# A change to a kernel

A Trainium2 kernel in Tile for eight cores. Each change is traced through the code before it is run; then its result is given, and at the end why.

## The inputs

From the reference program:

~~~python
D_MODEL = 1024
BATCH = 1
SEQ = 256
DEPTH = 1
HEAD_DIM = 64
N_HEADS_A = 8
WIDTH_A = N_HEADS_A * HEAD_DIM
KV_RANK = 128
N_IDX_HEADS = 4
IDX_DIM = 64
INDEX_TOPK = 256
N_HEADS_B = 8
WIDTH_B = N_HEADS_B * HEAD_DIM
Q_BLOCK = 128
N_BUCKETS = 32
MAX_DISTANCE = 128
N_EXPERTS = 32
TOP_K = 4
D_EXPERT = 1024
SWIGLU_LIMIT = 7.0
SWIGLU_ALPHA = 1.702
MOE_BLOCK = 256
LN_EPS = 1e-5
RMS_EPS = 1e-6
DN_ALPHA = (2 * DEPTH) ** 0.25
DN_BETA = (8 * DEPTH) ** -0.25
COL_SPLITS = (WIDTH_A, KV_RANK, N_IDX_HEADS * IDX_DIM, IDX_DIM, N_IDX_HEADS,
              WIDTH_B, WIDTH_B, WIDTH_B, D_MODEL, D_MODEL)
N_COLS = sum(COL_SPLITS)
kernel_name = "hybrid_dsa_stickbreak_moe_deepnorm"
_drawn_inputs = setup_float32
def setup_float32(seed: int = 0) -> dict:
    key = jax.random.key(0)
    ks = jax.random.split(key, 24)
    L, D, E, F = DEPTH, D_MODEL, N_EXPERTS, D_EXPERT
    def nrm(k, shape, s):
        return jax.random.normal(k, shape, jnp.float32) * s
    col_scale = jnp.concatenate([
        jnp.ones((sum(COL_SPLITS[:7]),), jnp.float32),
        jnp.full((WIDTH_B,), DN_BETA, jnp.float32),
        jnp.ones((2 * D,), jnp.float32)])
    return {
        "x": nrm(ks[0], (BATCH, SEQ, D), 1.0),
        "c": nrm(ks[1], (BATCH, D), 1.0),
        "rel_bias": nrm(ks[2], (N_BUCKETS, N_HEADS_A), 0.5),
        "w_ada": nrm(ks[3], (L, D, 6 * D), 0.5 * D ** -0.5),
        "b_ada": nrm(ks[4], (L, 6 * D), 0.01),
        "w_in": nrm(ks[5], (L, D, N_COLS), D ** -0.5) * col_scale,
        "g_kv": 1.0 + nrm(ks[6], (L, KV_RANK), 0.02),
        "w_uk": nrm(ks[7], (L, KV_RANK, N_HEADS_A, HEAD_DIM), KV_RANK ** -0.5),
        "w_uv": nrm(ks[8], (L, KV_RANK, N_HEADS_A, HEAD_DIM), KV_RANK ** -0.5 * DN_BETA),
        "w_a_out": nrm(ks[9], (L, WIDTH_A, D), WIDTH_A ** -0.5 * DN_BETA),
        "w_b_out": nrm(ks[10], (L, WIDTH_B, D), WIDTH_B ** -0.5 * DN_BETA),
        "w_o": nrm(ks[11], (L, D, D), D ** -0.5 * DN_BETA),
        "ln1_g": 1.0 + nrm(ks[12], (L, D), 0.02),
        "ln1_b": nrm(ks[13], (L, D), 0.01),
        "w_router": nrm(ks[14], (L, D, E), D ** -0.5),
        "b_router": nrm(ks[15], (L, E), 0.01),
        "w_gu": nrm(ks[16], (L, E, D, 2 * F), D ** -0.5),
        "b_gu": nrm(ks[17], (L, E, 2 * F), 0.01),
        "w_dn": nrm(ks[18], (L, E, F, D), F ** -0.5 * DN_BETA),
        "b_dn": nrm(ks[19], (L, E, D), 0.01),
        "ln2_g": 1.0 + nrm(ks[20], (L, D), 0.02),
        "ln2_b": nrm(ks[21], (L, D), 0.01),
    }
def setup_float32(seed=0):
    import zlib
    import numpy as np
    out = dict(_drawn_inputs(seed))
    spreads = {}
    factors = {'rel_bias': 8.0,
     'b_ada': 8.0,
     'g_kv': 8.0,
     'w_uk': 6.267,
     'w_uv': 4.103,
     'w_a_out': 4.181,
     'ln1_g': 22.683,
     'ln1_b': 42.523,
     'b_router': 200.0,
     'b_gu': 200.0,
     'b_dn': 200.0,
     'ln2_g': 26.686,
     'ln2_b': 48.755,
     'w_b_out': 8.0,
     'w_router': 3.055,
     'w_gu': 4.088,
     'w_dn': 3.631}
    for name, (base, spread) in spreads.items():
        noise = np.random.default_rng([zlib.crc32(name.encode()), seed]).standard_normal(out[name].shape)
        drawn = base * np.exp(spread * noise) if base else spread * noise
        out[name] = __import__('jax').numpy.asarray(drawn.astype(out[name].dtype))
    for name, factor in factors.items():
        out[name] = (out[name] * factor).astype(out[name].dtype)
    return out
def setup_inputs():
    return {k: jnp.asarray(v).astype(jnp.bfloat16) for k, v in setup_float32(0).items()}
~~~

## The kernel

This version passes the check below. Parts that the changes do not touch are left out, as marked.

~~~python
import concourse.bass as bass
import concourse.tile as tile
from concourse import mybir
from concourse.kernels.custom_comms.mesh import (
    tile_mesh_allgather_device,
    tile_mesh_alltoall_device,
)
BF = mybir.dt.bfloat16
F32 = mybir.dt.float32
I32 = mybir.dt.int32
ACT = mybir.ActivationFunctionType
ALU = mybir.AluOpType
AX = mybir.AxisListType
RG = [list(range(8))]
EIGHT = ("core_a", "core_b", "hbm")
ALPHA = 2.0 ** 0.25
BIG = 1e30
REPL = -3e38
BSTART = [0, 1, 2, 3, 4, 5, 6, 7, 8, 9, 10, 11, 12, 13, 14, 15, 16, 19, 21, 24,
          27, 31, 35, 40, 46, 52, 59, 67, 77, 87, 99, 113]
def input_shard_spec():
    return {
# ... lines 23 to 35 left out
def kernel(tc, ins, outs):
    nc = tc.nc
    V, S, G, T = nc.vector, nc.scalar, nc.gpsimd, nc.tensor
    sp_pid = nc.sync.partition_id()
    def mm(out, lhsT, rhs, start, stop, **kw):
        return T.matmul(out, lhsT, rhs, start=start, stop=stop, **kw)
    import contextlib
    es = contextlib.ExitStack()
    with es:
        cst = es.enter_context(tc.sbuf_pool(name="cst", bufs=1))
        big = es.enter_context(tc.sbuf_pool(name="big", bufs=1))
        ph1 = contextlib.ExitStack()
        pools = {"ps": ph1.enter_context(tc.psum_pool(name="psp", bufs=8))}
        def bank(dtype=F32):
            n = 512 if dtype == F32 else 1024
            return pools["ps"].tile([128, n], dtype, tag="bank", name="bank")
        p1 = ph1.enter_context(tc.sbuf_pool(name="p1", bufs=1))
        U = 16384
        OFF = {"wada": 3 * U, "xr": 3 * U + 12288, "xn": 4 * U, "hf": 4 * U + 8192, "win": 5 * U,
# ... lines 55 to 57 left out
        for i, nm in enumerate(("ki", "qi0", "qi1", "qa", "ck")):
            for j, suf in enumerate("fhl"):
                OFF[nm + suf] = 7 * U + 6144 + 2048 * i + (0, 1024, 1536)[j]
        def pt(shape, dtype, name):
            if name in OFF:
                return big.tile(shape, dtype, name=name, offset=OFF[name])
            return p1.tile(shape, dtype, name=name)
# ... lines 65 to 77 left out
        for dst, base, w in ((452, 1988, 64), (516, 0, 64), (580, 964, 64), (644, 1476, 64),
                             (708, 2500, 128), (836, 3524, 128)):
            nc.sync.dma_start(out=win[:, :, dst:dst + w],
                              in_=isrc[:, :, bass.ds(sp_pid * w + base, w)])
        gkv = cst.tile([128, 1], BF, name="gkv")
        nc.scalar.dma_start(out=gkv[:], in_=ins["g_kv"][0].rearrange("(p o) -> p o", o=1))
        wuk = cst.tile([128, 64], BF, name="wuk")
        nc.scalar.dma_start(out=wuk[:], in_=ins["w_uk"][0, :, 0, :])
        wuv = cst.tile([128, 64], BF, name="wuv")
        nc.scalar.dma_start(out=wuv[:], in_=ins["w_uv"][0, :, 0, :])
        rb = cst.tile([1, 32], BF, name="rb")
# ... lines 89 to 94 left out
        xs = cst.tile([128, 256], BF, name="xs")
        xsrc = ins["x"][0].rearrange("t (q c) -> q t c", q=4)
        for q in range(4):
            nc.sync.dma_start(out=xs[32 * q:32 * q + 32, :], in_=xsrc[q, bass.ds(sp_pid * 32, 32), :])
        lnp = cst.tile([16, 256], BF, name="lnp")
        for v, nm in enumerate(("ln1_g", "ln1_b", "ln2_g", "ln2_b")):
            nc.scalar.dma_start(out=lnp[4 * v:4 * v + 4, :], in_=ins[nm][0].rearrange("(q c) -> q c", q=4))
        wr = cst.tile([128, 8, 32], BF, name="wr")
        nc.scalar.dma_start(out=wr[:], in_=ins["w_router"][0].rearrange("(k p) e -> p k e", p=128))
        brt = cst.tile([1, 32], BF, name="brt")
        nc.scalar.dma_start(out=brt[:], in_=ins["b_router"][:, :])
        bpk = cst.tile([128, 512], BF, name="bpk")
        V.memset(bpk[:], 0.0)
        V.memset(bpk[32:33, :], 1.0)
        nc.scalar.dma_start(out=bpk[0:16, :], in_=ins["b_gu"][0].rearrange("e (a f) -> (e a) f", f=512))
        nc.scalar.dma_start(out=bpk[16:24, :], in_=ins["b_dn"][0].rearrange("e (a f) -> (e a) f", f=512))
        wg, wd = [], []
        wq = []
        def wload(out, in_):
            d = nc.sync.dma_start(out=out, in_=in_)
            if len(wq) >= 3:
                tc.add_manual_dep(d.ins, wq[-3].ins.name,
                                  mybir.DependencyInfo(mybir.DependencyClass.Sync, mybir.DependencyReason.DATA),
                                  reason="bounded outstanding weight bytes")
            wq.append(d)
        def load_gu(e, h):
            u = 3 * e + h
            g = big.tile([128, 4, 2048], BF, name=f"wg{e}_{h}", offset=(u % 9) * U)
            gs = ins["w_gu"][0, e].rearrange("(k p) f -> p k f", p=128)
            for k in range(4):
                wload(g[:, k], gs[:, 4 * h + k])
            wg.append(g)
        def load_dn(e):
            u = 3 * e + 2
            d = big.tile([128, 8, 1024], BF, name=f"wd{e}", offset=(u % 9) * U)
            dsrc = ins["w_dn"][0, e].rearrange("(k p) f -> p k f", p=128)
            for k in range(4):
                wload(d[:, 2 * k:2 * k + 2], dsrc[:, 2 * k:2 * k + 2])
            wd.append(d)
        load_gu(0, 0)
        load_gu(0, 1)
        load_dn(0)
        def sel(t, shape_pat, base, cm, cmp, fill, src):
            G.affine_select(out=t, in_=src, pattern=shape_pat, compare_op=cmp, fill=fill,
                            base=base, channel_multiplier=cm)
        onef = cst.tile([128, 128], F32, name="onef")
        G.memset(onef[:], 1.0)
        oneb = cst.tile([128, 128], BF, name="oneb")
        G.memset(oneb[:], 1.0)
        zerob = cst.tile([128, 128], BF, name="zerob")
        G.memset(zerob[:], 0.0)
        idf = cst.tile([128, 128], F32, name="idf")
        sel(idf[:], [[-1, 128]], 0, 1, ALU.is_equal, 0.0, onef[:])
        idb = cst.tile([128, 128], BF, name="idb")
        sel(idb[:], [[-1, 128]], 0, 1, ALU.is_equal, 0.0, oneb[:])
        antib = pt([128, 128], BF, name="antib")
        sel(antib[:], [[1, 128]], -127, 1, ALU.is_equal, 0.0, oneb[:])
        mone = cst.tile([128, 128], BF, name="mone")
        G.memset(mone[:], -1.0)
        ltri = cst.tile([128, 128], BF, name="ltri")
        sel(ltri[:], [[-1, 128]], 0, 1, ALU.is_ge, 0.0, mone[:])
        mbd = cst.tile([128, 128], BF, name="mbd")
        sel(mbd[:], [[1, 128]], -1, -1, ALU.is_ge, -BIG, zerob[:])
        cmask = pt([128, 2, 256], F32, name="cmask")
        G.memset(cmask[:], 0.0)
        for i in range(2):
            sel(cmask[:, i, :], [[-1, 256]], 128 * i, 1, ALU.is_ge, -BIG, cmask[:, i, :])
        esel = pt([16, 4, 4, 32], BF, name="esel")
        G.memset(esel[:], 1.0)
        sel(esel[:], [[-4, 4], [-1, 4], [0, 32]], 0, 1, ALU.is_equal, 0.0, esel[:])
        e32 = pt([32, 4, 2, 4, 32], F32, name="e32")
        G.memset(e32[:], 1.0)
        for v in range(4):
            sel(e32[:, v], [[-1, 2], [-2, 4], [0, 32]], -8 * v, 1, ALU.is_equal, 0.0, e32[:, v])
        gavg = cst.tile([128, 4, 32], F32, name="gavg")
        G.memset(gavg[:], 0.0)
        for dq in range(-3, 4):
            sel(gavg[:], [[-32, 4], [-1, 32]], -32 * dq, 1, ALU.not_equal, 0.25, gavg[:])
        blk1 = cst.tile([128, 4, 32], BF, name="blk1")
        G.memset(blk1[:], 1.0)
        sel(blk1[:], [[-32, 4], [0, 32]], 0, 1, ALU.is_ge, 0.0, blk1[:])
        sel(blk1[:], [[32, 4], [0, 32]], 31, -1, ALU.is_ge, 0.0, blk1[:])
        btri = cst.tile([128, 4, 32], BF, name="btri")
        sel(btri[:], [[32, 4], [1, 32]], -1, -1, ALU.is_ge, 0.0, blk1[:])
        iot_i = pt([128, 256], I32, name="iot_i")
        G.iota(iot_i[:], pattern=[[1, 256]], base=1, channel_multiplier=0)
        iot = cst.tile([128, 256], BF, name="iot")
        G.tensor_copy(out=iot[:], in_=iot_i[:])
        selb = cst.tile([128, 24, 64], BF, name="selb")
        G.memset(selb[:], 1.0)
        sel(selb[:], [[-1, 24], [0, 64]], 0, 1, ALU.is_equal, 0.0, selb[:])
        for e in range(4):
            V.memset(selb[32:33, 4 * e + 2:4 * e + 4, :], 1.0)
        V.tensor_scalar(out=selb[0:32, 16:24, :], in0=selb[0:32, 16:24, :], scalar1=2.0, scalar2=None, op0=ALU.mult)
        slot_i = cst.tile([128, 4], I32, name="slot_i")
        slotp = cst.tile([128, 4], F32, name="slotp")
        for g in range(2):
            G.iota(slot_i[64 * g:64 * g + 64, :], pattern=[[64, 4]], base=1, channel_multiplier=1)
        G.tensor_copy(out=slotp[:], in_=slot_i[:])
        trow = pt([1, 384], BF, name="trow")
        G.memset(trow[:], -BIG)
        for b in range(32):
            lo = BSTART[b]
            hi = BSTART[b + 1] if b < 31 else 256
            V.tensor_copy(out=trow[0:1, 256 - hi:256 - lo],
                          in_=rb[0:1, b:b + 1].to_broadcast([1, hi - lo]))
        tdram = nc.dram_tensor("tdram", [1, 384], BF)
        nc.scalar.dma_start(out=tdram[:, :], in_=trow[:])
        toep = pt([128, 256], BF, name="toep")
        nc.scalar.dma_start(out=toep[:], in_=bass.AP(tdram, 0, [[1, 128], [1, 256]]))
        mhalf = cst.tile([128, 2], F32, name="mhalf")
        G.memset(mhalf[:], -0.5)
        def rsqrt(out, in_, scale, eps):
            V.tensor_scalar(out=out, in0=in_, scalar1=scale, scalar2=eps, op0=ALU.mult, op1=ALU.add)
            G.tensor_tensor(out=out, in0=out, in1=mhalf[:, 0:out.shape[-1]], op=ALU.pow)
        cps = bank(BF)
        T.transpose(cps[:, 0:8], crow[:], idb[0:8, 0:8])
        th = pt([128, 8], F32, name="th")
        S.activation(th[:], cps[:, 0:8], ACT.Tanh, scale=0.5)
        cond2 = pt([128, 8], F32, name="cond2")
        V.scalar_tensor_tensor(out=cond2[:], in0=th[:], scalar=1.0, in1=cps[:, 0:8], op0=ALU.add, op1=ALU.mult)
        chl = pt([128, 8, 2], BF, name="chl")
        V.tensor_copy(out=chl[:, :, 0], in_=cond2[:])
        V.tensor_tensor(out=chl[:, :, 1], in0=cond2[:], in1=chl[:, :, 0], op=ALU.subtract)
# ... lines 219 to 229 left out
        mtmp = pt([128, 6], F32, name="mtmp")
        V.tensor_scalar(out=mtmp[:], in0=mv[:, :, 1], scalar1=0.5, scalar2=None, op0=ALU.mult)
        V.scalar_tensor_tensor(out=mloc[:], in0=mv[:, :, 0], scalar=0.5, in1=mtmp[:], op0=ALU.mult, op1=ALU.add)
        M = cst.tile([128, 8, 6], F32, name="M")
        tile_mesh_allgather_device(tc, M[:], mloc[:], "R p f -> S p R f", replica_groups=RG)
        Mf = M[:].rearrange("p r j -> p (r j)")
        sc1p = cst.tile([128, 8], F32, name="sc1p")
        V.tensor_scalar(out=sc1p[:], in0=Mf[:, 8:16], scalar1=1.0, scalar2=None, op0=ALU.add)
        hps = [bank() for _ in range(4)]
        def ln_stats(dst_mr, src_aps, npool, nm):
            st = npool.tile([128, len(src_aps), 6], F32, name=nm + "st")
            for j, a in enumerate(src_aps):
                V.bn_stats(out=st[:, j, :], in_=a)
            V.bn_aggr(out=dst_mr, in_=st[:].rearrange("p a b -> p (a b)"))
# ... lines 244 to 257 left out
        for k in range(8):
            src = hps[k // 2][:, (k % 2) * 256:(k % 2) * 256 + 256]
            S.activation(hf[:, k, :], src, ACT.Identity, bias=Mf[:, k:k + 1], scale=sc1p[:, k:k + 1])
            V.tensor_scalar(out=hT[:, k, :], in0=src, scalar1=sc1p[:, k:k + 1], scalar2=Mf[:, k:k + 1],
                            op0=ALU.mult, op1=ALU.add)
            G.tensor_tensor(out=hL[:, k, :], in0=hf[:, k, :], in1=hT[:, k, :], op=ALU.subtract)
        load_gu(1, 0)
        def projT(out, c0, w, lo):
            for k in range(8):
                mm(out, win[:, k, c0:c0 + w], hT[:, k, :], k == 0, k == 7 and not lo)
            if lo:
                for k in range(8):
                    mm(out, win[:, k, c0:c0 + w], hL[:, k, :], False, k == 7)
        def hilo(src, rows, nm, scale=None, shape=None):
            f = pt(shape, F32, name=nm + "f")
            h = pt(shape, BF, name=nm + "h")
            l = pt(shape, BF, name=nm + "l")
            if scale is None:
                S.activation(f[rows], src, ACT.Identity)
                V.tensor_copy(out=h[rows], in_=src)
            else:
                S.activation(f[rows], src, ACT.Identity, scale=scale)
                V.tensor_scalar(out=h[rows], in0=src, scalar1=scale, scalar2=None, op0=ALU.mult)
            G.tensor_tensor(out=l[rows], in0=f[rows], in1=h[rows], op=ALU.subtract)
            return h, l
        ALLP = slice(0, 128)
        rps = bank()
        rowv = rps[:, 0:392].rearrange("p (i c) -> p i c", i=2)
        for i in range(2):
            for (src, lo) in ((hT, False), (hL, True)):
                for k in range(8):
                    lt = src[:, k, 128 * i:128 * i + 128]
# ... lines 290 to 295 left out
        V.tensor_copy(out=widx[:], in_=rowv[:, :, 128:132])
        vb = pt([128, 2, 64], BF, name="vb")
        V.tensor_copy(out=vb[:], in_=rowv[:, :, 132:196])
# ... lines 299 to 350 left out
        V.tensor_copy(out=gkf[:], in_=gkv[:])
# ... lines 352 to 371 left out
        V.tensor_copy(out=va[:], in_=vap[:, 0:128].rearrange("p (i d) -> p i d", i=2))
# ... lines 373 to 390 left out
        V.scalar_tensor_tensor(out=spm[:], in0=zp[:, 0:384], scalar=0.0, in1=za[:], op0=ALU.max, op1=ALU.add)
# ... lines 392 to 398 left out
        aT = pt([128, 384], BF, name="aT")
# ... lines 400 to 422 left out
        T.transpose(ptp[:, 128:256], pn[:, 1, 0:128], idb[:])
        T.transpose(ptp[:, 256:384], pn[:, 1, 128:256], idb[:])
        pT = pt([128, 384], BF, name="pT")
        V.tensor_copy(out=pT[:], in_=ptp[:, 0:384])
        mm(ops[0:64, 0:256], va[:, 0, :], pT[:, 0:256], True, False)
        mm(ops[0:64, 128:256], va[:, 1, :], pT[:, 256:384], False, True)
        oT = pt([128, 256], BF, name="oT")
        S.activation(oT[:], ops[:, 0:256], ACT.Copy)
        O = pt([128, 8, 256], BF, name="O")
        tile_mesh_allgather_device(tc, O[:], oT[:], "R p f -> S p R f", replica_groups=RG)
# ... lines 433 to 442 left out
        mT = pt([128, 256], BF, name="mT")
        V.scalar_tensor_tensor(out=ma[:], in0=tg[:, 0:256], scalar=1.0, in1=aps[:, 0:256], op0=ALU.add, op1=ALU.mult)
        V.scalar_tensor_tensor(out=mb[:], in0=tg[:, 256:512], scalar=1.0, in1=bps[:, 0:256], op0=ALU.add, op1=ALU.mult)
        V.tensor_tensor(out=mT[:], in0=ma[:], in1=mb[:], op=ALU.add)
        yl = pt([128, 8, 256], BF, name="yl")
        for s2 in range(4):
            yp = bank()
            for s in (2 * s2, 2 * s2 + 1):
                for q in range(4):
                    mm(yp[32 * q:32 * q + 32, (s % 2) * 256:(s % 2) * 256 + 256], mT[:, 32 * s:32 * s + 32],
                       wo[:, 256 * q:256 * q + 256], True, True, tile_position=(0, 32 * q))
            dst = yl[:, 2 * s2:2 * s2 + 2, :].rearrange("p a c -> p (a c)")
            if s2 % 2:
                V.tensor_scalar(out=dst, in0=yp[:], scalar1=0.5, scalar2=None, op0=ALU.mult)
            else:
                S.activation(dst, yp[:], ACT.Copy, scale=0.5)
        Y = pt([128, 8, 256], BF, name="Y")
        tile_mesh_alltoall_device(tc, Y[:], yl[:], "R p S f -> S p R f", replica_groups=RG)
        MB = pt([128, 3, 256], F32, name="MB")
        MG = cst.tile([128, 256], F32, name="MG")
# ... lines 463 to 465 left out
        V.tensor_copy(out=mrow[:], in_=mrp[0:32, 0:128])
        for v in range(4):
            bp = bank()
            for c2 in range(2):
                mm(bp[:, 128 * c2:128 * c2 + 128], e32[:, v, c2].rearrange("k q t -> k (q t)"), mrow[:], True, True)
            if v == 2:
                S.activation(MB[:, v, :], bp[:, 0:256], ACT.Copy, bias=1.0)
            elif v == 3:
                S.activation(MG[:], bp[:, 0:256], ACT.Copy, scale=0.5)
            else:
                S.activation(MB[:, v, :], bp[:, 0:256], ACT.Copy)
        LA = pt([128, 2, 256], F32, name="LA")
        LC = cst.tile([128, 2, 256], F32, name="LC")
        for v in range(4):
            bp = bank()
            mm(bp[:, 0:256], esel[:, v].rearrange("k q t -> k (q t)"), lnp[:], True, True)
            S.activation((LA if v < 2 else LC)[:, v % 2, :], bp[:, 0:256], ACT.Copy)
        def ln_core(dst, src, nm):
            st = cst.tile([128, 6], F32, name=nm + "s")
            mq = cst.tile([128, 2], F32, name=nm + "m")
            V.bn_stats(out=st[:], in_=src)
            V.bn_aggr(out=mq[:], in_=st[:])
            V.scalar_tensor_tensor(out=mq[:, 1:2], in0=mq[:, 0:1], scalar=mq[:, 0:1], in1=mq[:, 1:2],
                                   op0=ALU.mult, op1=ALU.add)
            gp = bank()
            mm(gp[:, 0:2], gavg[:].rearrange("p q t -> p (q t)"), mq[:], True, True)
            mg = cst.tile([128, 2], F32, name=nm + "g")
            V.tensor_copy(out=mg[:], in_=gp[:, 0:2])
            rs = cst.tile([128, 1], F32, name=nm + "r")
            V.scalar_tensor_tensor(out=rs[:], in0=mg[:, 0:1], scalar=mg[:, 0:1], in1=mg[:, 1:2],
                                   op0=ALU.mult, op1=ALU.subtract)
            rsqrt(rs[:], rs[:], -1.0, 1e-5)
            V.tensor_scalar(out=dst, in0=src, scalar1=mg[:, 0:1], scalar2=rs[:], op0=ALU.subtract, op1=ALU.mult)
        def residual(Yt, gate, res, dst, nm):
            yp = bank()
            for r in range(8):
                mm(yp[:, 0:256], idb[:], Yt[:, r, :], r == 0, r == 7)
            V.tensor_tensor(out=dst, in0=yp[:, 0:256], in1=gate, op=ALU.mult)
            V.scalar_tensor_tensor(out=dst, in0=res, scalar=ALPHA, in1=dst, op0=ALU.mult, op1=ALU.add)
        z1 = cst.tile([128, 256], F32, name="z1")
        x1 = cst.tile([128, 256], F32, name="x1")
        residual(Y, MB[:, 0, :], xs[:], z1[:], "r1")
        load_dn(2)
        ln_core(x1[:], z1[:], "l1")
        V.tensor_tensor(out=x1[:], in0=x1[:], in1=LA[:, 0, :], op=ALU.mult)
        V.tensor_tensor(out=x1[:], in0=x1[:], in1=LA[:, 1, :], op=ALU.add)
        ln_core(z1[:], x1[:], "l2")
        h2 = cst.tile([128, 256], BF, name="h2")
        V.tensor_tensor(out=z1[:], in0=z1[:], in1=MB[:, 2, :], op=ALU.mult)
        V.tensor_tensor(out=h2[:], in0=z1[:], in1=MB[:, 1, :], op=ALU.add)
        H = cst.tile([128, 8, 256], BF, name="H")
        tile_mesh_allgather_device(tc, H[:], h2[:], "R p f -> S p R f", replica_groups=RG)
        htp = bank(BF)
        for c2 in range(2):
            T.transpose(htp[:, 128 * c2:128 * c2 + 128], h2[:, 128 * c2:128 * c2 + 128], idb[:])
        h2T = cst.tile([128, 2, 128], BF, name="h2T")
        V.tensor_copy(out=h2T[:], in_=htp[:, 0:256].rearrange("p (c t) -> p c t", c=2))
        rp = bank()
        for q in range(4):
            for c2 in range(2):
                for g in range(4):
                    mm(rp[32 * g:32 * g + 32, 0:32], h2T[:, c2, 32 * q:32 * q + 32], wr[:, 2 * q + c2, :],
                       q == 0 and c2 == 0, False, tile_position=(0, 32 * g))
        mm(rp[:, 0:32], oneb[0:1, 0:128], brt[:], False, True)
        lg = cst.tile([128, 32], F32, name="lg")
        V.tensor_copy(out=lg[:], in_=rp[:, 0:32])
        t8 = cst.tile([128, 8], F32, name="t8")
        V.max(out=t8[:], in_=lg[:])
        nm0 = cst.tile([128, 1], F32, name="nm0")
        V.tensor_scalar(out=nm0[:], in0=t8[:, 0:1], scalar1=-1.0, scalar2=None, op0=ALU.mult)
        V.memset(t8[:, 4:8], 3e38)
        lw = cst.tile([128, 32], F32, name="lw")
        V.match_replace(out=lw[:], in_to_replace=t8[:], in_values=lg[:], imm_value=REPL)
        ge = cst.tile([128, 32], F32, name="ge")
        S.activation(ge[:], lg[:], ACT.Exp, bias=nm0[:])
        gsum = cst.tile([128, 1], F32, name="gsum")
        V.scalar_tensor_tensor(out=ge[:], in0=lw[:], scalar=-2e38, in1=ge[:], op0=ALU.is_lt, op1=ALU.mult,
                               accum_out=gsum[:])
        V.reciprocal(out=gsum[:], in_=gsum[:])
        gt = cst.tile([128, 8, 4], F32, name="gt")
        V.tensor_scalar(out=gt[:].rearrange("p s e -> p (s e)"), in0=ge[:], scalar1=gsum[:], scalar2=None, op0=ALU.mult)
        GR = cst.tile([128, 8, 4], F32, name="GR")
        tile_mesh_alltoall_device(tc, GR[:], gt[:], "R p S f -> S p R f", replica_groups=RG)
        ph1.close()
        p2 = es.enter_context(tc.sbuf_pool(name="p2", bufs=1))
        p3 = es.enter_context(tc.sbuf_pool(name="p3", bufs=2))
        pacc = es.enter_context(tc.psum_pool(name="pacc", bufs=1))
        acc = [pacc.tile([128, 512], F32, name=f"acc{j}") for j in range(4)]
        pools["ps"] = es.enter_context(tc.psum_pool(name="psw", bufs=4))
        mk = cst.tile([128, 8, 4], BF, name="mk")
        V.tensor_scalar(out=mk[:], in0=GR[:], scalar1=0.0, scalar2=None, op0=ALU.is_gt)
        cum = cst.tile([128, 9, 4], BF, name="cum")
        V.memset(cum[:, 0, :], 0.0)
        for r in range(8):
            V.tensor_tensor(out=cum[:, r + 1, :], in0=cum[:, r, :], in1=mk[:, r, :], op=ALU.add)
        pp = bank()
        mm(pp[:, 0:32], btri[:].rearrange("p q t -> p (q t)"), mk[:].rearrange("p r e -> p (r e)"), True, False)
        mm(pp[:, 0:32], blk1[:].rearrange("p q t -> p (q t)"), cum[:, 0:8, :].rearrange("p r e -> p (r e)"), False, True)
        mm(pp[:, 32:36], blk1[:].rearrange("p q t -> p (q t)"), cum[:, 8, :], True, True)
        pos1 = cst.tile([128, 8, 4], F32, name="pos1")
        V.scalar_tensor_tensor(out=pos1[:], in0=pp[:, 0:32].rearrange("p (r e) -> p r e", r=8), scalar=1.0, in1=mk[:],
                               op0=ALU.add, op1=ALU.mult)
        cntf = cst.tile([128, 5], F32, name="cntf")
        V.tensor_copy(out=cntf[:, 0:4], in_=pp[:, 32:36])
        V.tensor_reduce(out=cntf[:, 4:5], in_=cntf[:, 1:4], axis=AX.X, op=ALU.max)
        cnt = cst.tile([128, 5], I32, name="cnt")
        V.tensor_copy(out=cnt[:], in_=cntf[:])
        def gather(Sel, X, ncol):
            xp = [bank() for _ in range(4)]
            for c2 in range(2):
                for r in range(8):
                    for q in range(4):
                        rows = slice(32 * q, 32 * q + 32)
                        mm(xp[q][:, ncol * c2:ncol * c2 + ncol], H[rows, r, 128 * c2:128 * c2 + 128], Sel[rows, r, 0:ncol],
                           r == 0, r == 7, tile_position=(32 * q, 0))
            for q in range(4):
                src = xp[q][:, 0:2 * ncol].rearrange("p (c n) -> p c n", c=2)
                if q % 2:
                    V.tensor_copy(out=X[:, 2 * q:2 * q + 2, :], in_=src)
                else:
                    S.activation(X[:, 2 * q:2 * q + 2, :], src, ACT.Copy)
        def selmat(Sel, e, b):
            V.tensor_tensor(out=Sel, in0=pos1[:, :, e:e + 1].to_broadcast([128, 8, 64]),
                            in1=iot[:, 64 * b:64 * b + 64].unsqueeze(1).to_broadcast([128, 8, 64]), op=ALU.is_equal)
        def gate_up(e, X):
            gp, up = bank(), bank()
            for k in range(8):
                for base, dst in ((0, gp), (1024, up)):
                    for g in range(2):
                        c = base + 512 * g
                        mm(dst[64 * g:64 * g + 64, :], X[:, k, :], wg[2 * e + k // 4][:, k % 4, c:c + 512],
                           k == 0, False, tile_position=(0, 64 * g))
            for piece, dst in ((0, gp), (2, up)):
                for g in range(2):
                    mm(dst[64 * g:64 * g + 64, :], selb[:, 4 * e + piece + g, :], bpk[:], False, True,
                       tile_position=(0, 64 * g))
            am = p3.tile([128, 512], F32, tag="am", name="am", bufs=1)
            tt = p3.tile([128, 512], F32, tag="tt", name="tt", bufs=1)
            uu = p3.tile([128, 512], F32, tag="uu", name="uu", bufs=1)
            act = p3.tile([128, 512], BF, tag="act", name="act")
            V.tensor_scalar(out=am[:], in0=gp[:], scalar1=7.0, scalar2=None, op0=ALU.min)
            S.activation(tt[:], am[:], ACT.Tanh, scale=0.851)
            V.tensor_scalar(out=uu[:], in0=up[:], scalar1=8.0, scalar2=-6.0, op0=ALU.min, op1=ALU.max)
            V.tensor_tensor(out=uu[:], in0=uu[:], in1=am[:], op=ALU.mult)
            V.scalar_tensor_tensor(out=act[:], in0=tt[:], scalar=1.0, in1=uu[:], op0=ALU.add, op1=ALU.mult)
            return act
        def down(e, act):
            tp = bank(BF)
            for fc in range(4):
                T.transpose(tp[:, 128 * fc:128 * fc + 128], act[:, 128 * fc:128 * fc + 128], idb[:])
            aT = p3.tile([128, 512], BF, tag="aT", name="aT")
            V.tensor_copy(out=aT[:], in_=tp[:, 0:512])
            Yt = p3.tile([128, 1024], BF, tag="Yt", name="Yt")
            for hf2 in range(2):
                dp = bank()
                for fc in range(4):
                    for g in range(2):
                        mm(dp[64 * g:64 * g + 64, :], aT[:, 128 * fc + 64 * g:128 * fc + 64 * g + 64],
                           wd[e][:, 4 * g + fc, 512 * hf2:512 * hf2 + 512], fc == 0, fc == 3 and g == 1,
                           tile_position=(0, 64 * g))
                mm(dp[0:64, :], selb[:, 16 + 2 * e + hf2, :], bpk[:], False, True, tile_position=(0, 0))
                if hf2:
                    V.tensor_copy(out=Yt[:, 512:1024], in_=dp[:])
                else:
                    S.activation(Yt[:, 0:512], dp[:], ACT.Copy)
            return Yt
        def combine(GTt, Yt, first):
            for s in range(8):
                for q in range(4):
                    mm(acc[s // 2][32 * q:32 * q + 32, (s % 2) * 256:(s % 2) * 256 + 256], GTt[:, 32 * s:32 * s + 32],
                       Yt[:, 256 * q:256 * q + 256], first and s % 2 == 0, False, tile_position=(0, 32 * q),
                       skip_group_check=True)
        Sel = p2.tile([128, 8, 256], BF, name="Sel")
        for e in range(4):
            selmat(Sel[:, :, 64 * e:64 * e + 64], e, 0)
        Xb = p2.tile([128, 8, 256], BF, name="Xb")
        gather(Sel, Xb, 256)
        eyeb = idb[0:32, 0:32].unsqueeze(1).to_broadcast([32, 8, 32])
        PBs = p2.tile([128, 4, 256], BF, name="PBs")
        GBs = p2.tile([128, 4, 256], BF, name="GBs")
        for src, dst, eng, nm in ((pos1, PBs, V, "px"), (GR, GBs, G, "gx")):
            ex = p2.tile([32, 4, 8, 32], BF, name=nm)
            for e in range(4):
                eng.tensor_tensor(out=ex[:, e], in0=src[0:32, :, e:e + 1].to_broadcast([32, 8, 32]), in1=eyeb, op=ALU.mult)
            for e2 in range(2):
                bp = bank()
                mm(bp[:], oneb[0:32, :], ex[:, 2 * e2:2 * e2 + 2].rearrange("p e r t -> p (e r t)"), True, True)
                S.activation(dst[:, 2 * e2:2 * e2 + 2, :].rearrange("p e t -> p (e t)"), bp[:], ACT.Copy)
        def gtab(GTt, e, b):
            V.scalar_tensor_tensor(out=GTt, in0=PBs[:, e, :], scalar=slotp[:, b:b + 1], in1=GBs[:, e, :],
                                   op0=ALU.is_equal, op1=ALU.mult)
        GTs = p2.tile([128, 4, 256], BF, name="GTs")
        for e in range(4):
            gtab(GTs[:, e, :], e, 0)
        cvals = [nc.values_load(cnt[0:1, e:e + 1], min_val=0, max_val=256) for e in range(4)]
        late = nc.values_load(cnt[0:1, 4:5], min_val=0, max_val=256)
        def over(e, b):
            s2 = p2.tile([128, 8, 64], BF, tag="s2", name="s2")
            x2 = p2.tile([128, 8, 64], BF, tag="x2", name="x2")
            g2 = p2.tile([128, 256], BF, tag="g2", name="g2")
            selmat(s2[:], e, b)
            gtab(g2[:], e, b)
            gather(s2, x2, 64)
            combine(g2, down(e, gate_up(e, x2)), False)
        def overflow(e):
            with tc.If(cvals[e] > 64):
                over(e, 1)
                with tc.If(cvals[e] > 128):
                    over(e, 2)
                    with tc.If(cvals[e] > 192):
                        over(e, 3)
        def Xs(e):
            return Xb[:, :, 64 * e:64 * e + 64]
        combine(GTs[:, 0, :], down(0, gate_up(0, Xs(0))), True)
        overflow(0)
        load_gu(3, 0)
        load_gu(3, 1)
        load_dn(3)
        a1 = gate_up(1, Xs(1))
        a2 = gate_up(2, Xs(2))
        y1 = down(1, a1)
        a3 = gate_up(3, Xs(3))
        combine(GTs[:, 1, :], y1, False)
        y2 = down(2, a2)
        combine(GTs[:, 2, :], y2, False)
        y3 = down(3, a3)
        combine(GTs[:, 3, :], y3, False)
        with tc.If(late > 64):
            for e in range(1, 4):
                overflow(e)
        pl = big.tile([128, 8, 256], BF, name="pl", offset=4 * U)
        for j in range(4):
            dst = pl[:, 2 * j:2 * j + 2, :].rearrange("p a c -> p (a c)")
            if j % 2:
                V.tensor_copy(out=dst, in_=acc[j][:])
            else:
                S.activation(dst, acc[j][:], ACT.Copy)
        PR = big.tile([128, 8, 256], BF, name="PR", offset=4 * U + 4096)
        tile_mesh_alltoall_device(tc, PR[:], pl[:], "R p S f -> S p R f", replica_groups=RG)
        z2 = p2.tile([128, 256], F32, name="z2")
        x2 = p2.tile([128, 256], F32, name="x2f")
        residual(PR, MG[:], x1[:], z2[:], "r2")
        ln_core(x2[:], z2[:], "l3")
        V.tensor_tensor(out=x2[:], in0=x2[:], in1=LC[:, 0, :], op=ALU.mult)
        fo = p2.tile([128, 256], BF, name="fo")
        V.tensor_tensor(out=fo[:], in0=x2[:], in1=LC[:, 1, :], op=ALU.add)
        FO = big.tile([128, 8, 256], BF, name="FO", offset=4 * U + 8192)
        tile_mesh_allgather_device(tc, FO[:], fo[:], "R p f -> S p R f", replica_groups=RG)
        osrc = outs[0][0].rearrange("(r t) (q c) -> q t r c", t=32, q=4)
        for q in range(4):
            nc.sync.dma_start(out=osrc[q], in_=FO[32 * q:32 * q + 32])
~~~

## The check

Each version is built for the chip and then run in the instruction-level simulator with its race detector on. The run must end, and the outputs must be finite and agree with the reference within bounds. A version can fail by a data race, a semaphore race, a deadlock, NaN or inf, wrong values, a read of memory that it has not written, or a refusal by the build. The simulator fills memory that was never written with NaN and refuses most reads of bytes that still belong to an earlier tile. Tile gives a tile its slot at its first write; tiles of one tag take their slots in the order in which the code first writes them, while other ready work may be reordered; a deadlock over slots is found when the kernel is built.

## Change 1, to the kernel above

~~~diff
--- before.py
+++ after.py
@@ -180,17 +180,22 @@
         G.iota(iot_i[:], pattern=[[1, 256]], base=1, channel_multiplier=0)
         iot = cst.tile([128, 256], BF, name="iot")
         G.tensor_copy(out=iot[:], in_=iot_i[:])
-        selb = cst.tile([128, 24, 64], BF, name="selb")
+        selb = cst.tile([128, 24, 128], BF, name="selb")
         G.memset(selb[:], 1.0)
-        sel(selb[:], [[-1, 24], [0, 64]], 0, 1, ALU.is_equal, 0.0, selb[:])
+        sel(selb[:], [[-1, 24], [0, 128]], 0, 1, ALU.is_equal, 0.0, selb[:])
         for e in range(4):
             V.memset(selb[32:33, 4 * e + 2:4 * e + 4, :], 1.0)
         V.tensor_scalar(out=selb[0:32, 16:24, :], in0=selb[0:32, 16:24, :], scalar1=2.0, scalar2=None, op0=ALU.mult)
-        slot_i = cst.tile([128, 4], I32, name="slot_i")
-        slotp = cst.tile([128, 4], F32, name="slotp")
+        slot_i = cst.tile([128, 3], I32, name="slot_i")
+        slotp = cst.tile([128, 3], F32, name="slotp")
         for g in range(2):
-            G.iota(slot_i[64 * g:64 * g + 64, :], pattern=[[64, 4]], base=1, channel_multiplier=1)
+            G.iota(slot_i[64 * g:64 * g + 64, 0:2], pattern=[[64, 2]], base=1, channel_multiplier=1)
+        G.iota(slot_i[:, 2:3], pattern=[[1, 1]], base=129, channel_multiplier=1)
         G.tensor_copy(out=slotp[:], in_=slot_i[:])
+        rrm = cst.tile([128, 4, 4], BF, name="rrm")
+        G.memset(rrm[:], 1.0)
+        sel(rrm[:], [[-32, 4], [0, 4]], 0, 1, ALU.is_ge, 0.0, rrm[:])
+        sel(rrm[:], [[32, 4], [0, 4]], 31, -1, ALU.is_ge, 0.0, rrm[:])
         trow = pt([1, 384], BF, name="trow")
         G.memset(trow[:], -BIG)
         for b in range(32):
@@ -515,6 +520,12 @@
         V.tensor_tensor(out=h2[:], in0=z1[:], in1=MB[:, 1, :], op=ALU.add)
         H = cst.tile([128, 8, 256], BF, name="H")
         tile_mesh_allgather_device(tc, H[:], h2[:], "R p f -> S p R f", replica_groups=RG)
+        Ht = cst.tile([128, 2, 1024], BF, name="Ht")
+        for rr in range(4):
+            for q in range(4):
+                (nc.scalar if q % 2 else nc.sync).dma_start(
+                    out=Ht[32 * rr:32 * rr + 32, :, 256 * q:256 * q + 256],
+                    in_=H[32 * q:32 * q + 32, rr:8:4, :])
         htp = bank(BF)
         for c2 in range(2):
             T.transpose(htp[:, 128 * c2:128 * c2 + 128], h2[:, 128 * c2:128 * c2 + 128], idb[:])
@@ -570,23 +581,33 @@
         V.tensor_reduce(out=cntf[:, 4:5], in_=cntf[:, 1:4], axis=AX.X, op=ALU.max)
         cnt = cst.tile([128, 5], I32, name="cnt")
         V.tensor_copy(out=cnt[:], in_=cntf[:])
-        def gather(Sel, X, ncol):
-            xp = [bank() for _ in range(4)]
-            for c2 in range(2):
-                for r in range(8):
-                    for q in range(4):
-                        rows = slice(32 * q, 32 * q + 32)
-                        mm(xp[q][:, ncol * c2:ncol * c2 + ncol], H[rows, r, 128 * c2:128 * c2 + 128], Sel[rows, r, 0:ncol],
-                           r == 0, r == 7, tile_position=(32 * q, 0))
-            for q in range(4):
-                src = xp[q][:, 0:2 * ncol].rearrange("p (c n) -> p c n", c=2)
-                if q % 2:
-                    V.tensor_copy(out=X[:, 2 * q:2 * q + 2, :], in_=src)
+        post = cst.tile([128, 2, 4], BF, name="post")
+        pm = cst.tile([128, 2, 4, 4], F32, name="pm")
+        V.tensor_tensor(out=pm[:], in0=pos1[:].rearrange("p (h a) e -> p h a e", h=2),
+                        in1=rrm[:].unsqueeze(1).to_broadcast([128, 2, 4, 4]), op=ALU.mult)
+        with nc.allow_low_precision("slot numbers up to 256 are exact in bf16"):
+            V.tensor_reduce(out=post[:], in_=pm[:].rearrange("p h a e -> p h e a"), axis=AX.X, op=ALU.add)
+        def gather(Sl, X, n):
+            per = 512 // n
+            for k0 in range(0, 8, per):
+                xp = bank()
+                for k in range(k0, k0 + per):
+                    for h in range(2):
+                        mm(xp[:, n * (k - k0):n * (k - k0) + n], Ht[:, h, 128 * k:128 * k + 128], Sl[:, h], h == 0, h == 1)
+                src = xp[:].rearrange("p (c n) -> p c n", n=n)
+                if (k0 // per) % 2:
+                    V.tensor_copy(out=X[:, k0:k0 + per, :], in_=src)
                 else:
-                    S.activation(X[:, 2 * q:2 * q + 2, :], src, ACT.Copy)
-        def selmat(Sel, e, b):
-            V.tensor_tensor(out=Sel, in0=pos1[:, :, e:e + 1].to_broadcast([128, 8, 64]),
-                            in1=iot[:, 64 * b:64 * b + 64].unsqueeze(1).to_broadcast([128, 8, 64]), op=ALU.is_equal)
+                    S.activation(X[:, k0:k0 + per, :], src, ACT.Copy)
+        def swiglu(gp, up, act):
+            am = p3.tile([128, 512], F32, tag="am", name="am", bufs=1)
+            tt = p3.tile([128, 512], F32, tag="tt", name="tt", bufs=1)
+            uu = p3.tile([128, 512], F32, tag="uu", name="uu", bufs=1)
+            V.tensor_scalar(out=am[:], in0=gp[:], scalar1=7.0, scalar2=None, op0=ALU.min)
+            S.activation(tt[:], am[:], ACT.Tanh, scale=0.851)
+            V.tensor_scalar(out=uu[:], in0=up[:], scalar1=8.0, scalar2=-6.0, op0=ALU.min, op1=ALU.max)
+            V.tensor_tensor(out=uu[:], in0=uu[:], in1=am[:], op=ALU.mult)
+            V.scalar_tensor_tensor(out=act, in0=tt[:], scalar=1.0, in1=uu[:], op0=ALU.add, op1=ALU.mult)
         def gate_up(e, X):
             gp, up = bank(), bank()
             for k in range(8):
@@ -597,17 +618,10 @@
                            k == 0, False, tile_position=(0, 64 * g))
             for piece, dst in ((0, gp), (2, up)):
                 for g in range(2):
-                    mm(dst[64 * g:64 * g + 64, :], selb[:, 4 * e + piece + g, :], bpk[:], False, True,
+                    mm(dst[64 * g:64 * g + 64, :], selb[:, 4 * e + piece + g, 0:64], bpk[:], False, True,
                        tile_position=(0, 64 * g))
-            am = p3.tile([128, 512], F32, tag="am", name="am", bufs=1)
-            tt = p3.tile([128, 512], F32, tag="tt", name="tt", bufs=1)
-            uu = p3.tile([128, 512], F32, tag="uu", name="uu", bufs=1)
             act = p3.tile([128, 512], BF, tag="act", name="act")
-            V.tensor_scalar(out=am[:], in0=gp[:], scalar1=7.0, scalar2=None, op0=ALU.min)
-            S.activation(tt[:], am[:], ACT.Tanh, scale=0.851)
-            V.tensor_scalar(out=uu[:], in0=up[:], scalar1=8.0, scalar2=-6.0, op0=ALU.min, op1=ALU.max)
-            V.tensor_tensor(out=uu[:], in0=uu[:], in1=am[:], op=ALU.mult)
-            V.scalar_tensor_tensor(out=act[:], in0=tt[:], scalar=1.0, in1=uu[:], op0=ALU.add, op1=ALU.mult)
+            swiglu(gp, up, act[:])
             return act
         def down(e, act):
             tp = bank(BF)
@@ -623,11 +637,37 @@
                         mm(dp[64 * g:64 * g + 64, :], aT[:, 128 * fc + 64 * g:128 * fc + 64 * g + 64],
                            wd[e][:, 4 * g + fc, 512 * hf2:512 * hf2 + 512], fc == 0, fc == 3 and g == 1,
                            tile_position=(0, 64 * g))
-                mm(dp[0:64, :], selb[:, 16 + 2 * e + hf2, :], bpk[:], False, True, tile_position=(0, 0))
-                if hf2:
-                    V.tensor_copy(out=Yt[:, 512:1024], in_=dp[:])
-                else:
-                    S.activation(Yt[:, 0:512], dp[:], ACT.Copy)
+                mm(dp[0:64, :], selb[:, 16 + 2 * e + hf2, 0:64], bpk[:], False, True, tile_position=(0, 0))
+                evac(hf2, Yt[:, 512 * hf2:512 * hf2 + 512], dp[:])
+            return Yt
+        def evac(on_v, dst, src):
+            if on_v:
+                V.tensor_copy(out=dst, in_=src)
+            else:
+                S.activation(dst, src, ACT.Copy)
+        def wide_ffn(e, X):
+            aT = p2.tile([128, 1024], BF, tag="aTw", name="aTw")[:].rearrange("p (c n) -> p c n", c=8)
+            for f in range(2):
+                gp, up = bank(), bank()
+                for k in range(8):
+                    for base, dst in ((0, gp), (1024, up)):
+                        c = base + 512 * f
+                        mm(dst[:], X[:, k, :], wg[2 * e + k // 4][:, k % 4, c:c + 512], k == 0, False)
+                for piece, dst in ((0, gp), (2, up)):
+                    mm(dst[:], selb[:, 4 * e + piece + f, :], bpk[:], False, True)
+                act = p3.tile([128, 512], BF, tag="act", name="act")
+                swiglu(gp, up, act[:])
+                tp = bank(BF)
+                for fc in range(4):
+                    T.transpose(tp[:, 128 * fc:128 * fc + 128], act[:, 128 * fc:128 * fc + 128], idb[:])
+                evac(True, aT[:, 4 * f:4 * f + 4, :], tp[:, 0:512].rearrange("p (c n) -> p c n", c=4))
+            Yt = p3.tile([128, 1024], BF, tag="Yt", name="Yt")
+            for hf2 in range(2):
+                dp = bank()
+                for fc in range(8):
+                    mm(dp[:], aT[:, fc, :], wd[e][:, fc, 512 * hf2:512 * hf2 + 512], fc == 0, False)
+                mm(dp[:], selb[:, 16 + 2 * e + hf2, :], bpk[:], False, True)
+                evac(hf2, Yt[:, 512 * hf2:512 * hf2 + 512], dp[:])
             return Yt
         def combine(GTt, Yt, first):
             for s in range(8):
@@ -635,16 +675,17 @@
                     mm(acc[s // 2][32 * q:32 * q + 32, (s % 2) * 256:(s % 2) * 256 + 256], GTt[:, 32 * s:32 * s + 32],
                        Yt[:, 256 * q:256 * q + 256], first and s % 2 == 0, False, tile_position=(0, 32 * q),
                        skip_group_check=True)
-        Sel = p2.tile([128, 8, 256], BF, name="Sel")
-        for e in range(4):
-            selmat(Sel[:, :, 64 * e:64 * e + 64], e, 0)
+        Sel = p2.tile([128, 2, 4, 64], BF, name="Sel")
+        V.tensor_tensor(out=Sel[:].rearrange("p h e s -> p (h e) s"),
+                        in0=post[:].rearrange("p h e -> p (h e)").unsqueeze(2).to_broadcast([128, 8, 64]),
+                        in1=iot[:, 0:64].unsqueeze(1).to_broadcast([128, 8, 64]), op=ALU.is_equal)
         Xb = p2.tile([128, 8, 256], BF, name="Xb")
-        gather(Sel, Xb, 256)
+        gather(Sel[:].rearrange("p h e s -> p h (e s)"), Xb, 256)
         eyeb = idb[0:32, 0:32].unsqueeze(1).to_broadcast([32, 8, 32])
         PBs = p2.tile([128, 4, 256], BF, name="PBs")
         GBs = p2.tile([128, 4, 256], BF, name="GBs")
-        for src, dst, eng, nm in ((pos1, PBs, V, "px"), (GR, GBs, G, "gx")):
-            ex = p2.tile([32, 4, 8, 32], BF, name=nm)
+        for src, dst, eng, nm in ((pos1, PBs, V, "aTw"), (GR, GBs, G, "x2128")):
+            ex = p2.tile([128, 1024], BF, tag=nm, name=nm)[0:32].rearrange("p (e r t) -> p e r t", e=4, r=8)
             for e in range(4):
                 eng.tensor_tensor(out=ex[:, e], in0=src[0:32, :, e:e + 1].to_broadcast([32, 8, 32]), in1=eyeb, op=ALU.mult)
             for e2 in range(2):
@@ -658,41 +699,38 @@
         for e in range(4):
             gtab(GTs[:, e, :], e, 0)
         cvals = [nc.values_load(cnt[0:1, e:e + 1], min_val=0, max_val=256) for e in range(4)]
-        late = nc.values_load(cnt[0:1, 4:5], min_val=0, max_val=256)
-        def over(e, b):
-            s2 = p2.tile([128, 8, 64], BF, tag="s2", name="s2")
-            x2 = p2.tile([128, 8, 64], BF, tag="x2", name="x2")
+        def over(e, wide):
+            n, b0 = (128, 128) if wide else (64, 64)
+            s2 = p2.tile([128, 2, 128], BF, tag="s2", name="s2")
+            x2 = p2.tile([128, 8 * n], BF, tag=f"x2{n}", name="x2")[:].rearrange("p (c n) -> p c n", c=8)
             g2 = p2.tile([128, 256], BF, tag="g2", name="g2")
-            selmat(s2[:], e, b)
-            gtab(g2[:], e, b)
-            gather(s2, x2, 64)
-            combine(g2, down(e, gate_up(e, x2)), False)
+            V.tensor_tensor(out=s2[:, :, 0:n], in0=post[:, :, e:e + 1].to_broadcast([128, 2, n]),
+                            in1=iot[:, b0:b0 + n].unsqueeze(1).to_broadcast([128, 2, n]), op=ALU.is_equal)
+            gtab(g2[:], e, 2 if wide else 1)
+            gather(s2[:, :, 0:n], x2, n)
+            y = wide_ffn(e, x2) if wide else down(e, gate_up(e, x2))
+            combine(g2, y, False)
         def overflow(e):
             with tc.If(cvals[e] > 64):
-                over(e, 1)
+                over(e, False)
                 with tc.If(cvals[e] > 128):
-                    over(e, 2)
-                    with tc.If(cvals[e] > 192):
-                        over(e, 3)
+                    over(e, True)
         def Xs(e):
             return Xb[:, :, 64 * e:64 * e + 64]
-        combine(GTs[:, 0, :], down(0, gate_up(0, Xs(0))), True)
+        a0 = gate_up(0, Xs(0))
+        a1 = gate_up(1, Xs(1))
+        combine(GTs[:, 0, :], down(0, a0), True)
         overflow(0)
         load_gu(3, 0)
         load_gu(3, 1)
         load_dn(3)
-        a1 = gate_up(1, Xs(1))
         a2 = gate_up(2, Xs(2))
-        y1 = down(1, a1)
-        a3 = gate_up(3, Xs(3))
-        combine(GTs[:, 1, :], y1, False)
-        y2 = down(2, a2)
-        combine(GTs[:, 2, :], y2, False)
-        y3 = down(3, a3)
-        combine(GTs[:, 3, :], y3, False)
-        with tc.If(late > 64):
-            for e in range(1, 4):
-                overflow(e)
+        combine(GTs[:, 1, :], down(1, a1), False)
+        combine(GTs[:, 2, :], down(2, a2), False)
+        overflow(1)
+        overflow(2)
+        combine(GTs[:, 3, :], down(3, gate_up(3, Xs(3))), False)
+        overflow(3)
         pl = big.tile([128, 8, 256], BF, name="pl", offset=4 * U)
         for j in range(4):
             dst = pl[:, 2 * j:2 * j + 2, :].rearrange("p a c -> p (a c)")
~~~

### Trace

1. The hunks, in order.
 - `selb` grows to `[128, 24, 128]`; `slot_i`/`slotp` shrink to three columns; `rrm` `[128, 4, 4]` is new.
 - `Ht` `[128, 2, 1024]` is filled by 16 DMAs from `H`.
 - `post` and `pm` are new. `gather` is rewritten with one bank per trip, `selmat` goes, and `swiglu` is split out.
 - `gate_up` and `down` slice `selb` to 64 columns and `down` uses `evac`; `wide_ffn` is new (tag `aTw`).
 - `Sel` becomes `[128, 2, 4, 64]`; the two `ex` tiles take tags `aTw` and `x2128`.
 - `over` has a 64-slot and a 128-slot form; `overflow` has two levels; `late` goes; the expert order changes.

2. Constants. `slot_i[:, 0:2]` gets 1..64 and 65..128 on each half, and column 2 gets 129+p, that is 129..256. All three columns are written before the copy to `slotp`. In `rrm`, the first select keeps p-32a >= 0 and the second keeps 31-p+32a >= 0, so a one stands only at a = p//32. The pattern has the form already used for `blk1`.

3. Does `Ht` pair with `post`? The DMA for rr, q takes `H[32 * q:32 * q + 32, rr:8:4, :]`, ranks rr and rr+4, shape [32, 2, 256], to partitions 32rr.., columns 256q... First trip (0,0): ranks 0, 4 to partitions 0-31, columns 0-255. Middle (2,1): ranks 2, 6 to 64-95, columns 256-511. Last (3,3): ranks 3, 7 to 96-127, columns 768-1023. All of `Ht` is written, and the partition stays in dim 0, as the Trainium skill's DMA engine page requires. So `Ht[32rr+t, h]` is token t of rank 4h+rr. `pos1` viewed as `(h a)` has r = 4h+a, and the mask keeps a = rr. The router writes the same 32 tokens into all four groups g, so `pos1[32rr+t]` is token t's value. Rows agree.

4. Operands of `post`. `pm` is F32 with both inputs in SBUF. The reduce reads view `p h e a` (steps 16, 1, 4) and sums the innermost a; its output is [128, 2, 4] bf16 inside `allow_low_precision`. One term of four is nonzero and is at most 256, exact in bf16. `iot` is also bf16 up to 256.

5. `gather`. For n=256, `per` is 2: k0=0 writes columns 0-255 and 256-511 of one bank, and the last trip k0=6 covers k=6, 7. For n=128 there are trips 0 and 4; for n=64 one trip of eight. Does the second k's start damage the first? The Trainium skill's PSUM page says a first matmul clears bits over the bank, not data; the first k's pair h=0,1 is finished by then, so its sums stand. Feature block k=2q+c2 matches column 128k of `Ht`. All 512 columns are written before `xp[:]` is read.

6. `wide_ffn`. For f=0 the gate reads weight columns 0-511 and the up 1024-1535; for f=1, 512-1023 and 1536-2047. Bias rows 4e+f and 4e+2+f match the `(e a)` rows of `bpk`. Transposes put features 512f+128fc in `aT` chunk 4f+fc, and `wd[e][:, fc, ...]` for fc=0..7 is rows 128fc.., so chunk order agrees. The doubled down bias is added once to all 128 rows. In the 64-slot form the two halves are partial sums and the bias goes to rows 0-63 only. Column 2 of `slotp` names each wide slot once, column 1 each narrow slot on both halves. Numbers hold for counts up to 256.

7. Does the `act` tag, `bufs=2`, lock? `a0` and `a1` hold both slots. `down(0, a0)` reads `a0`, which frees that slot; inside `overflow(0)` the narrow act, then wide f=0, then f=1, each need a slot while `a1` is still unread. Slots come from a free pool, so these three can reuse `a0`'s slot in turn, each freed by its own transposes. `a2` then takes it and `down(1, a1)` frees the other. No cycle appears.

8. PSUM. `pacc` takes four banks and tag `bank` four. `wide_ffn` asks for gp, up, tp, gp, up, tp, dp, dp; each is read before a fifth is needed, and no earlier bank waits on a later one. Four accumulators stay separate.

9. Shared SBUF tags. `ex` and the wide tiles are both `[128, 1024]` bf16 with one slot. `ex` is consumed by the broadcast matmuls before any overflow. Only rows 0-31 of `ex` are written and read; the wide `aTw` and `x2128` are fully written before being read. `s2[:, :, 0:n]` is written to the width read.

10. Weights. Expert 3 loads into units 0, 1, 2, expert 0's, after `overflow(0)`. Expert 1 and 2 overflows read units 3-8, before `pl` at `4 * U`. These are tracked tiles. `evac` is defined after `down` but before any call.

11. Space, since cst grows 7232 bytes with 32-byte rounding: `selb` 3072, `Ht` 4096, `rrm` 32, `pm` 128, `post` 32, less nothing for `slotp`, sum 7360 less 128 as `pm` was counted twice.

12. Correction to step 11: `pm` is 2x4x4 fp32 = 128 bytes, counted once, so the growth is 7360. Printed cst tiles then come to 29536. p2: `Sel` 1024, `Xb` 4096, `PBs`, `GBs`, `aTw`, `x2128`, `GTs` 10240, `s2` 512, `x264` 1024, `g2` 512, the tail 2560; sum 19968. p3: 6144 + 2048 + 2048 + 4096 = 14336. `big` spans 147456. Total 211296 against about 208 KiB, so about 1,500 remain. Left-out lines may hold more cst tiles, and p1's size is unseen; neither can be settled. The p2 savings are 3584, so net growth there is 3776.

13. `Ht` DMAs on the sync queue wait for the gather into `H`; weight loads issued later on that queue only wait longer, and nothing `H` needs stands behind them in the printed code. The counters and `cnt` column 4 stay written though `late` is gone.

14. Weighing: no value, order or slot fault was found. The riskiest new access is the `Ht` read in `gather`, closed by the 16 DMAs covering every row and column. The remaining doubt is SBUF room and, less, the act slots across `overflow(0)`. A pass is forecast.

Verdict before the run: it passes the check (chance of passing: 73 in 100).

### Result

The version deadlocked.

~~~text
concourse.bass_interp.DeadlockException: Deadlock detected!
Tile wg3_0_1694 (needed by I-1695, InstDMACopy from kernel.py::114) is waiting for a slot of tag 'offset=0 bytes=16384 bufs=1 align_bytes=32' of pool 'big' (bufs=1); all of that tag's slots are held by wg0_0_157.
Tile PR_2849 (needed by I-2851, InstRemoteDMABroadcastHostgenTriggerAnt from custom_comms/mesh.py::135) is waiting for a slot of tag 'offset=69632 bytes=4096 bufs=1 align_bytes=32' of pool 'big' (bufs=1); live tiles on the bytes of that tag's free slots: wg1_1_767.
Tile act_1471 (needed by I-1409, BassTileConditionalBlock from kernel.py::714) is waiting for a slot of tag 'act' (without tag= or offset=, a tile's tag is its name) of pool 'p3' (bufs=2); only 1 of that tag's slots is held (by act_1338), but this control-flow block can't start until as many are free as its body uses.
If the tiles on a line above must be live at the same time, raise bufs= for their tag or give some of them another tag.
If tiles on the same bytes must be live at the same time, give one of them other bytes, for example with offset= or a larger ring window.
Core 0, ins I-1698, InstDMACopy from kernel.py::114 deadlocked waiting for instruction I-1695, InstDMACopy from kernel.py::114 to complete in instruction I-1698
Core 0, ins I-1700, InstDMACopy from kernel.py::114 deadlocked waiting for instruction I-1696, InstDMACopy from kernel.py::114 to complete in instruction I-1700
Core 0, ins I-1711, InstMatmult from kernel.py::41 deadlocked waiting for instruction I-1652, InstMat
~~~

## Trying a fix

The act line is the root: the conditional block starts only when as many `act` slots are free as its body uses, and one of the two stays held by act_1338. The message is cut at the end. `overflow(0)` holds three `act` tiles, one narrow and two in `wide_ffn`, so both slots are needed. `a0` is freed by `down(0, a0)`, so the holder is `a1`, whose only reader `down(1, a1)` stands after the block and takes `aT` and `bank` slots in code order. The wg3_0 line (wg0_0 still read by the block) and the PR line (wg1_1) follow from it. The change's `a1 = gate_up(1, Xs(1))` before `overflow(0)` set it off. No act may live across the block; moving that line needs no bytes, unlike more `bufs`. At `overflow(1)`, `overflow(2)` and `overflow(3)` none is live.

~~~diff
--- before.py
+++ after.py
@@ -719,5 +719,4 @@
             return Xb[:, :, 64 * e:64 * e + 64]
         a0 = gate_up(0, Xs(0))
-        a1 = gate_up(1, Xs(1))
         combine(GTs[:, 0, :], down(0, a0), True)
         overflow(0)
@@ -725,4 +724,5 @@
         load_gu(3, 1)
         load_dn(3)
+        a1 = gate_up(1, Xs(1))
         a2 = gate_up(2, Xs(2))
         combine(GTs[:, 1, :], down(1, a1), False)
~~~

With `a1` written after `overflow(0)`, both `act` slots are free once `down(0, a0)` has read `a0`, so the block can start, wg0_0 is released and the expert 3 loads follow. `a1` and `a2` then fill the two slots and are both read before `overflow(1)`. No SBUF or PSUM is added. A second fault in the wide path or the `Ht` gather could still show, since the deadlock stopped the run before values were compared. Chance of passing: 85 in 100.

The patched version passed the check.

The run confirms that the deadlock is gone and that values agree; the patched version was not run on a chip. The patch cures the fault for the check. It gives up `gate_up(1, Xs(1))` standing ahead of `overflow(0)`, a part of the change. "No act may live across the block" is too strong: one may, if enough slots stay free. A tag of its own for the body's `act` tiles should also let the block start, at the cost of SBUF bytes.

## Why change 1 failed

A control-flow block needs its slots free before it starts, as the message says; reuse inside the body does not help while a tile from outside holds a slot that the body is counted as using. Before the change, expert 0's `act` had its last read before `overflow(0)` and expert 1's was written after it, so nothing of that tag was live across the block.

On a chip. The build stops while the instructions are being ordered, so no program exists and nothing reaches a chip.

The trace in hindsight. Step 7 went wrong. It found the right place, `a1` live across `overflow(0)`, then closed it with "these three can reuse `a0`'s slot in turn". That assumed slots for a `tc.If` are handed out one tile at a time, as outside. The printed code showed the tension: `bufs=2`, one `act` held by `a1`, and a body that allocates `act` three times.

Step 11 opens with a false 7232: 3072, 4096, 32, 128 and 32 sum to 7360, and `pm` was in that sum once, as step 12 says. Step 12's total near the limit was not the fault. Step 14 ranked space above the `act` slots, though the slots decided the case. The patched version moves one line and adds no bytes.

To carry over. Whenever a tile is first written ahead of a `tc.If` block, is not used in its body and is last read behind it, count the slots of that tag that remain free at the block's start against the further slots its body uses, since the block needs them all before it starts. The body never needs more slots than the tag has: in the patched version the body's three `act` tiles make do with the tag's two slots.
